# A change to a kernel

A Trainium2 kernel in Tile. Each change is traced through the code before it is run; then its result is given, and at the end why.

## The inputs

From the reference program:

~~~python
D_MODEL = 1024
BATCH = 1
SEQ = 1024
DEPTH = 1
GDN_HEADS = 4
GDN_DK = 128
GDN_DV = 128
GDN_CONV = 4
GDN_CHUNK = 64
MLSTM_HEADS = 4
MLSTM_DK = 128
MLSTM_DV = 128
MLSTM_CHUNK = 64
NSA_HEADS = 8
NSA_GROUPS = 2
NSA_HPG = NSA_HEADS // NSA_GROUPS
NSA_DH = 64
CMP_BLOCK = 32
CMP_STRIDE = 16
SEL_BLOCK = 64
SEL_TOPN = 4
WINDOW = 512
Q_BLOCK = 128
REL_BUCKETS = 32
REL_MAX_DIST = 128
N_BRANCH = 3
BRANCH_W = 512
D_FF = -(-8 * D_MODEL // (3 * 256)) * 256
PLE_DIM = 256
EPS = 1e-6
NEG = -1e30
FORCE_SCORE = 1e4
IN_SIZES = [
    GDN_HEADS * GDN_DK, GDN_HEADS * GDN_DK, GDN_HEADS * GDN_DV, GDN_HEADS * GDN_DV, GDN_HEADS, GDN_HEADS,
    MLSTM_HEADS * MLSTM_DK, MLSTM_HEADS * MLSTM_DK, MLSTM_HEADS * MLSTM_DV, MLSTM_HEADS * MLSTM_DV, MLSTM_HEADS, MLSTM_HEADS,
    NSA_HEADS * NSA_DH] + [NSA_GROUPS * NSA_DH] * 6 + [NSA_HEADS * 3, N_BRANCH * D_MODEL]
D_IN = sum(IN_SIZES)
kernel_name = "hybrid_gdn_mlstm_nsa_block"
~~~

The reference program's inputs, by name, type and shape:

~~~text
x: float32 [1, 1024, 1024]
p: float32 [1, 1, 1024, 256]
rel_bias: float32 [32, 8]
norm_mix: float32 [1, 1024]
w_in: float32 [1, 1024, 8488]
conv_w: float32 [1, 4, 1536]
gdn_a_log: float32 [1, 4]
gdn_dt_bias: float32 [1, 4]
gdn_norm: float32 [1, 128]
mlstm_b_i: float32 [1, 4]
mlstm_b_f: float32 [1, 4]
mlstm_norm: float32 [1, 128]
nsa_q_norm: float32 [1, 64]
nsa_k_norm: float32 [1, 3, 64]
nsa_cmp_pe: float32 [1, 2, 32, 64]
nsa_w_cmp: float32 [1, 2, 32, 64, 64]
w_branch: float32 [1, 3, 512, 1024]
w_out: float32 [1, 1024, 1024]
norm_ffn: float32 [1, 1024]
w_ffn_in: float32 [1, 1024, 5632]
w_ffn_out: float32 [1, 2816, 1024]
norm_ple: float32 [1, 1024]
w_ple_gate: float32 [1, 1024, 1024]
w_ple_proj: float32 [1, 256, 1024]
~~~

## The kernel

This version passes the check below. Parts that the changes do not touch are left out, as marked.

~~~python
import math
from contextlib import ExitStack
import numpy as np
import concourse.bass as bass
import concourse.tile as tile
from concourse import mybir
from concourse._compat import with_exitstack
from concourse.ap import AP
F32 = mybir.dt.float32
F32R = mybir.dt.float32r
I32 = mybir.dt.int32
AF = mybir.ActivationFunctionType
OP = mybir.AluOpType
AX = mybir.AxisListType
P = 128
S = 1024
D = 1024
NT = S // P
KC = D // P
DFF = 2816
NFP = DFF // 256
W_BUFS = 4, 5
NORM_LAG = 6.0
A_BUFS = {"u": 8, "x": 6, "c": 10}
B_BUFS = 10
L_BUFS = 71
ATT_RATE = 3.8
ATT_POOL = ()
MG_ATT = 10
U_AT = 9
X_PARTS = 2
COMBINE_LAG = 8.0
GATES_AHEAD = 4
X_AHEAD = 4
EPS = 1e-6
NEG = -1e30
BIG = 1e9
_CONST_COLS = {}
_SETUP_COLS = {}
def _bucket(dist):
    d = np.maximum(dist, 0)
    df = np.maximum(d, 1).astype(np.float64)
    large = 16 + np.floor(np.log(df / 16) / math.log(8.0) * 16 + 1e-9 * (d > 16)).astype(np.int64)
    large = np.minimum(large, 31)
    return np.where(d < 16, d, large)
def _constants():
    f = np.float32
    cols, early = [], []
    def add(name, a, setup=False):
        a = np.asarray(a, f).reshape(P, -1)
        to, at = (early, _SETUP_COLS) if setup else (cols, _CONST_COLS)
        at[name] = (sum(c.shape[1] for c in to), a.shape[1])
        to.append(a)
    m = np.arange(P)
    add("ident", np.eye(P))
    add("flip", np.eye(P)[::-1], True)
    same = (m[:, None] // 64) == (m[None] // 64)
    add("blk", same)
    add("tri", same & (m[:, None] <= m[None]), True)
    sel = np.zeros((P, 4, P))
    sel[:64, 0] = 1
    sel[64:, 1] = 1
    sel[63, 2] = 1
    sel[127, 3] = 1
    add("sel", sel, True)
    j = m[:, None] % 64
    i = np.arange(64)[None]
    add("stacki", j == i)
    add("cmask", np.where(i >= j, 0.0, NEG))
    def lev(r, c, s):
        return (r // (2 * s) == c // (2 * s)) & ((r // s) % 2 == 0) & ((c // s) % 2 == 1)
# ... lines 72 to 76 left out
    add("far", far)
    t = np.arange(S).reshape(NT, P).T
    cur = t // 64
    jj = np.arange(16)[None, None]
# ... lines 81 to 86 left out
    def onehot(dist, shift):
        b = _bucket(dist)
        o = np.zeros((33, dist.size), f)
        o[b.ravel(), np.arange(dist.size)] += 1.0
        if shift:
            o[31] -= 1.0
        neg = dist.ravel() < 0
        o[:32, neg] = 0.0
        o[32] = np.where(neg, NEG, 0.0)
        return o
    y = np.arange(384)
    near = onehot(255 - y, True)
    b, q = np.meshgrid(np.arange(16), np.arange(128), indexing="ij")
    cmp_ = onehot(992 - (16 * q + b), False)
    return np.concatenate(cols, 1), np.concatenate(early, 1), np.concatenate([near, cmp_], 1)
_C128, _CSET, _C33 = _constants()
def _rows(w):
    return w.reshape(-1, P, w.shape[1]).transpose(1, 0, 2)
_MG = ([0, 1, 2], [3, 4, 5], [6, 7], [8, 9], [10, 11])
def _blocks(w_in, w_branch, w_out, w_ffn_in, w_ffn_out, w_ple_gate, w_ple_proj):
    out = []
    def cols(w, *cs):
        out.append(np.concatenate([_rows(w[:, c:c + n]) for c, n in cs], 2).reshape(P, -1))
    out.append(w_ple_proj.reshape(2, P, D).transpose(1, 0, 2).reshape(P, -1))
    rows = np.zeros((D, 256), w_in.dtype)
    for dst, src, n in ((0, 2048, 4), (4, 4108, 4), (8, 2052, 4), (12, 4104, 4), (16, 5392, 24)):
        rows[:, dst:dst + n] = w_in[:, src:src + n]
    cols(rows, (0, 256))
    def gates(b):
        cols(w_in, (5416 + 256 * b, 256))
    for h in range(4):
        c = 128 * h
        cols(w_in, (c, 128), (512 + c, 128))
# ... lines 120 to 128 left out
    for b in _MG[4]:
        gates(b)
    wc = w_branch[2].reshape(2, 4, 64, D).transpose(1, 0, 2, 3).reshape(512, D)
    for w in (w_branch[0], w_branch[1], wc):
        cols(w, (0, 512))
# ... lines 134 to 157 left out
    chan = [a[n].reshape(8, P).T for n in ("norm_mix", "norm_ffn", "norm_ple")]
# ... lines 159 to 175 left out
_CH = {"mix": (0, 8), "ffn": (8, 8), "ple": (16, 8), "conv": (24, 48), "gdn": (72, 1), "mls": (73, 1),
       "pe": (74, 64), "rowb": (138, 1)}
def bc(ap, shape):
    return ap.to_broadcast(list(shape))
_HALF = range(0, 4), range(4, 8)
class Trunk:
    def __init__(self, ctx, tc, x, p, w, relb, chan, rowp, wcmp, c128, cset, c33, out, dbg=None):
        self.tc, self.nc, self.ctx = tc, tc.nc, ctx
        self.x, self.p, self.w, self.relb, self.chan_d, self.rowp_d = x, p, w, relb, chan, rowp
        self.wcmp, self.c128_d, self.cset_d, self.c33_d, self.out = wcmp, c128, cset, c33, out
        self.dbg = dbg or {}
        self.sides = []
        self.u2 = {}
        self.pe_time, self.lagging = 0.0, []
        self.flags = set()
        self.nblk, self.keys, self.credit = 0, {}, 0.0
    def mm(self, out, lhsT, rhs, start=True, stop=True):
        self.nc.tensor.matmul(out, lhsT, rhs, start=start, stop=stop)
    def tr(self, out, in_):
        n = in_.shape[0]
        self.nc.tensor.transpose(out, in_, self.ident[:n, :n])
    def a4(self, name, dt=F32, tag="c"):
        return self.apool.tile([P, 1032], dt, tag=tag, name=name, bufs=A_BUFS[tag])
    def b2(self, name, dt=F32):
        return self.bpool.tile([P, 512], dt, tag="b", name=name, bufs=B_BUFS)
    def s2(self, name):
        return self.stage.tile([P, 512], F32, tag="s", name=name)
    def l2(self, name, dt=F32, pool=None):
        return (pool or self.late).tile([P, 512], dt, tag="l", name=name)
    def ahead(self, names, depth, load):
        queue, got = list(names), {}
        def get(name):
            while queue and (name not in got or len(got) <= depth):
                n = queue.pop(0)
                got[n] = load(n)
            return got.pop(name)
        return get
    def small(self, name, shape, dt=F32, bufs=None):
        return self.spool.tile(list(shape), dt, tag=name, name=name, **({"bufs": bufs} if bufs else {}))
    def ps(self, name, tag="sd"):
        return self.psum.tile([P, 512], F32, tag=tag, name=name, bufs=self.psbufs[tag])
    def dump(self, name, ap, col=None):
        if name in self.dbg:
            d = self.dbg[name]
            self.nc.sync.dma_start(d if col is None else d[col], ap)
    def rsqrt(self, x, tag, y=None):
        nc = self.nc
        shp = list(x.shape)
        y = y if y is not None else self.small("rsq_y" + tag, shp)
        t = self.small("rsq_t" + tag, shp)
        nc.vector.tensor_scalar(y.bitcast(I32), x.bitcast(I32), -0.5, 1597463007.0, OP.mult, OP.add)
        for _ in range(3):
            nc.vector.tensor_tensor(t, y, y, OP.mult)
            nc.vector.scalar_tensor_tensor(t, t, -0.5, x, OP.mult, OP.mult)
            nc.vector.scalar_tensor_tensor(y, t, 1.5, y, OP.add, OP.mult)
        return y
    def rsqrt_col(self, x, tag):
        nc = self.nc
        y = self.small("rsq_y" + tag, [P, 1], bufs=2)
        t = self.small("rsq_t" + tag, [P, 1], bufs=2)
        nc.vector.tensor_scalar(y.bitcast(I32), x.bitcast(I32), -0.5, 1597463007.0, OP.mult, OP.add)
        c = 1.0
        for _ in range(3):
            nc.vector.scalar_tensor_tensor(t, y, x, y, OP.mult, OP.mult)
            nc.vector.scalar_tensor_tensor(y, t, -3.0 / (c * c), y, OP.add, OP.mult)
            c = -0.5 * c ** 3
        return y, c
    def split(self, hi, lo, src, scale=None):
        nc = self.nc
        if scale is None:
            nc.scalar.activation(hi, src, AF.Copy)
            nc.vector.tensor_tensor(lo, src, hi.bitcast(F32), OP.subtract)
        else:
            nc.scalar.activation(hi, src, AF.Copy, scale=scale)
            nc.vector.scalar_tensor_tensor(lo, src, scale, hi.bitcast(F32), OP.mult, OP.subtract)
    def later(self, lag, fn):
        self.lagging.append((self.pe_time + lag, fn))
    def passed(self, us):
        self.pe_time += us
        while self.lagging and self.lagging[0][0] <= self.pe_time:
            self.lagging.pop(0)[1]()
    def advance(self, n):
        self.credit += n
        n = int(self.credit)
        self.credit -= n
        while n > 0 and self.sides:
            moved = False
            for g in list(self.sides):
                try:
                    r = next(g)
                except StopIteration:
                    self.sides.remove(g)
                    moved = True
                    continue
                if r != "wait":
                    moved = True
                    n -= 1
                    if n <= 0:
                        break
            if not moved:
                return
    def drain_sides(self):
        while self.sides:
            before = len(self.sides)
            moved = False
            for g in list(self.sides):
                try:
                    if next(g) != "wait":
                        moved = True
                except StopIteration:
                    self.sides.remove(g)
                    moved = True
            assert moved, "sides wait for each other"
    def need(self, *flags):
        while not all(f in self.flags for f in flags):
            yield "wait"
    def run_blocks(self, blocks, rate, both=0, first=None):
        nc = self.nc
        n = len(blocks)
        where = []
        for _, key, *_ in blocks:
            if key is None or key not in self.keys:
                self.keys[key] = self.nblk
                self.nblk += 1
            where.append(self.nblk - 1 if key is None else self.keys[key])
        def load(i):
            if i < n:
                self.raw[i] = []
                for q in range(4):
                    t = self.wpool.tile([P, 512], F32, tag="wraw", name="wraw", bufs=W_BUFS[0])
                    nc.sync.dma_start(t, self.w[where[i], :, q * 512:q * 512 + 512])
                    self.raw[i].append(t)
        def halve(i):
            if i < n:
                parts = self.raw.pop(i)
                if len(blocks[i]) > 2:
                    parts = blocks[i][2](parts)
                self.wsplit[i] = []
                for t in parts:
                    hi = self.wpool.tile([P, 512], F32R, tag="whi", name="whi", bufs=W_BUFS[1])
                    lo = self.wpool.tile([P, 512], F32R, tag="wlo", name="wlo", bufs=W_BUFS[1])
                    nc.scalar.activation(hi, t, AF.Copy)
                    eng = nc.vector if len(blocks[i]) == 2 and len(self.wsplit[i]) % 2 < both else nc.gpsimd
                    eng.tensor_tensor(lo, t, hi.bitcast(F32), OP.subtract)
                    self.wsplit[i].append((hi, lo))
        self.raw, self.wsplit = {}, {}
        load(0)
        if first:
            first()
            with self.tc.issue_after(self.squared):
                halve(0)
        else:
            halve(0)
        load(1)
        for i, (fn, *_) in enumerate(blocks):
            halve(i + 1)
            load(i + 2)
            for _ in fn(self.wsplit.pop(i)):
                self.advance(rate)
    @staticmethod
    def wcols(wb, kcs, kc, cs):
        o = kc * (2048 // kcs) + cs.start
        return tuple(t[:, o % 512:o % 512 + cs.stop - cs.start] for t in wb[o // 512])
    def chan_block(self, u, evac, ncols=2, kcs=KC, hfs=(0, 1), halves_first=False):
        def gen(wb):
            order = [(ct, hf) for ct in range(ncols) for hf in hfs]
            if halves_first:
                order = [(ct, hf) for hf in hfs for ct in range(ncols)]
            for ct, hf in order:
                cs = slice(ct * P, ct * P + P)
                ps = self.ps("mm", "mm")
                for kc in range(kcs):
                    uh, ul = u(kc, hf)
                    wh, wl = self.wcols(wb, kcs, kc, cs)
                    self.mm(ps, wh, uh, kc == 0, False)
                    self.mm(ps, wh, ul, False, False)
                    self.mm(ps, wl, uh, False, kc == kcs - 1)
                    if kc % 2 == 1 and kc < kcs - 1:
                        yield
                evac(ct, hf, ps)
                self.passed(kcs * 0.64)
                yield
        return gen
    def tok_block(self, u, evac, kcs=KC, nsplit=1, tts=range(NT)):
        def gen(wb):
            n = 2048 // kcs // nsplit
            for tt in tts:
                for s in range(nsplit):
                    ps = self.ps("mm", "mm")
                    cs = slice(s * n, s * n + n)
                    for kc in range(kcs):
                        uh, ul = u(kc, tt)
                        wh, wl = self.wcols(wb, kcs, kc, cs)
                        self.mm(ps[:, :n], uh, wh, kc == 0, False)
                        self.mm(ps[:, :n], uh, wl, False, False)
                        self.mm(ps[:, :n], ul, wh, False, kc == kcs - 1)
                        if kc == 3 and kcs > 4:
                            yield
                    evac(tt, s, ps)
                    self.passed(kcs * n / 800)
                    yield
        return gen
    def norm_rows(self, src, tt, xn, tag):
        nc = self.nc
        sq = self.small("nr_ssq" + tag, [P, 1], bufs=3)
        self.squared = nc.scalar.activation(xn, src, AF.Square, scale=D ** -0.5, accum_out=sq).ins
        nc.vector.tensor_scalar(sq, sq, EPS, None, OP.add)
        r, c = self.rsqrt_col(sq, "nr" + tag)
        nc.vector.tensor_scalar(xn, src, r, c, OP.mult, OP.mult)
    def to_channels(self, xns, hf, gain, name, tag="sd"):
        res = []
        for kc in range(KC):
            ps = self.ps("trx", tag)
            for q in range(4):
                self.tr(ps[:, q * P:q * P + P], xns[q][:, kc * P:kc * P + P])
            t = self.upool.tile([P, 1024], F32R, tag="u", name=name) if hf else self.a4(name, F32R, "u")
            hi, lo = t[:, 0:512], t[:, 512:1024]
            self.split(hi, lo, ps, gain[:, kc:kc + 1])
            res.append((hi, lo))
        return res
    def setup(self):
        nc = self.nc
        self.ident = self.cpool.tile([P, P], F32, name="ident")
        ch = self.cpool.tile([P, self.chan_d.shape[1]], F32, name="chan")
        self.chan = {k: ch[:, o:o + n] for k, (o, n) in _CH.items()}
        self.xts = [self.a4("xt")[:, :D] for _ in range(NT)]
        nc.scalar.dma_start(self.ident, self.c128_d[:, :P])
        for tt in range(4):
            self.fetch_x(tt)
        nc.scalar.dma_start(ch, self.chan_d)
    def fetch_x(self, tt):
        w = D // X_PARTS
        for i in range(0, D, w):
            self.nc.sync.dma_start(self.xts[tt][:, i:i + w], self.x[tt * P:tt * P + P, i:i + w])
    def setup2(self):
        nc = self.nc
        self.pts = [self.b2("pt") for _ in range(4)]
        for i in range(4):
            nc.sync.dma_start(self.pts[i][:, :].rearrange("p (t c) -> p t c", t=2),
                              self.p[256 * i:256 * i + 256].rearrange("(t p) c -> p t c", p=P))
        for tt in range(4, NT):
            self.fetch_x(tt)
        c = self.spool.tile([P, self.c128_d.shape[1] - P], F32, name="c128")
        nc.sync.dma_start(c, self.c128_d[:, P:])
        for k, (o, n) in _CONST_COLS.items():
            if k != "ident":
                setattr(self, k, c[:, o - P:o - P + n])
        self.qm = self.qm.rearrange("p (s c) -> p s c", c=64)
        c = self.a4("cset", tag="x")
        nc.sync.dma_start(c[:, :self.cset_d.shape[1]], self.cset_d)
        for k, (o, n) in _SETUP_COLS.items():
            setattr(self, k, c[:, o:o + n])
        self.selm = self.sel.rearrange("p (s c) -> p s c", c=P)
        self.uh, self.xns = {}, {}
        self.norm_x(0)
    def norm_x(self, hf):
        self.xns[hf] = []
        for tt in _HALF[hf]:
            xn = self.a4("xn", tag="x")[:, :D]
            self.norm_rows(self.xts[tt], tt, xn, "x")
            self.xns[hf].append(xn)
    def split_u(self, hf):
        self.uh[hf] = self.to_channels(self.xns.pop(hf), hf, self.chan["mix"], "u")
    def load_gains(self):
        nc = self.nc
        rp = self.b2("rowp")
        nc.sync.dma_start(rp[:, :260], bc(self.rowp_d, [P, 260]))
        coef = self.coef = self.small("coef", [P, 8])
        nc.scalar.activation(coef[:, 0:4], rp[:, 0:4], AF.Exp)
        nc.vector.tensor_scalar(coef[:, 0:4], coef[:, 0:4], -1.0, None, OP.mult)
        nc.vector.memset(coef[:, 4:8], -1.0)
        gk = self.gk = self.small("gk", [P, 3, 64])
        nc.vector.tensor_tensor(gk, rp[:, 68:260].rearrange("p (i d) -> p i d", d=64),
                                bc(rp[:, 4:68].unsqueeze(1), [P, 3, 64]), OP.mult)
        nc.vector.tensor_scalar(gk, gk, 0.125, None, OP.mult)
    def u(self, kc, hf):
        hi, lo = self.uh[hf][kc]
        return hi, lo
    def utok(self, kc, tt):
        hi, lo = self.uh[tt // 4][kc]
        s = slice((tt % 4) * P, (tt % 4) * P + P)
        return hi[:, s], lo[:, s]
    def gates_block(self):
        nc = self.nc
        rows = self.a4("gaterows", tag="x")
        bias = self.small("rowbias", [P, 1])
        def evac(ct, hf, ps):
            if hf == 0:
                self.tc.keep_in_program_order(
                    nc.vector.tensor_tensor(bias, self.chan["rowb"], self.rowscale, OP.mult))
            nc.scalar.activation(rows[:40, hf * 512:hf * 512 + 512], ps[:40], AF.Identity,
                                 bias=bias[:40], scale=self.rowscale[:40])
            if hf == 1:
                self.flags.add("rows")
        self.gaterows = rows
        return self.chan_block(self.u, evac, ncols=1)
    def gates_side(self):
        nc = self.nc
        sm = self.small
        yield from self.need("rows")
        ps = self.ps("gtr")
        for tt in range(NT):
# ... lines 478 to 485 left out
        nc.scalar.activation(az, az, AF.Exp, scale=-1.0)
# ... lines 487 to 502 left out
        ps = self.ps("gcum")
# ... lines 504 to 524 left out
        ps = self.ps("mtr")
# ... lines 526 to 533 left out
        ps = self.ps("mtr2")
# ... lines 535 to 538 left out
        ps = self.ps("msel")
# ... lines 540 to 574 left out
        nc.scalar.activation(emt, mt, AF.Exp, scale=-1.0)
# ... lines 576 to 584 left out
    def row_bcast(self, col, name):
        nc = self.nc
        d = self.b2(name + "_d")
        d3 = d[:, :].rearrange("p (t c) -> p t c", c=64)
        nc.gpsimd.tensor_tensor(d3, bc(self.stacki.unsqueeze(1), [P, NT, 64]),
                                bc(col.unsqueeze(2), [P, NT, 64]), OP.mult)
        ps = self.ps(name)
        self.mm(ps, self.blk, d)
        return ps
    def gdn_blocks(self, h):
        nc = self.nc
        st = self.gd[h] = {}
        def evac(which):
            def f(ct, hf, ps):
                n = which[ct]
                sl = slice(hf * 512, hf * 512 + 512)
                if n == "z":
                    if hf == 0:
                        st["z"] = self.a4("zs", tag="x")
                    nc.scalar.activation(st["z"][:, sl], ps, AF.Tanh, scale=0.5)
                    nc.vector.scalar_tensor_tensor(st["z"][:, sl], st["z"][:, sl], 1.0, ps, OP.add, OP.mult)
                else:
                    if hf == 0:
                        st[n] = self.a4("x" + n, tag="x")
                        nc.gpsimd.memset(st[n][:, 0:3], 0.0)
                    nc.scalar.activation(st[n][:, 3 + hf * 512:3 + hf * 512 + 512], ps, AF.Copy)
                if hf == 1:
                    self.flags.add(("g", h, n))
            return f
        return [(self.chan_block(self.u, evac("qk")), None), (self.chan_block(self.u, evac("vz")), None)]
    def conv_silu(self, xs, tap, name):
        nc = self.nc
        w = self.chan["conv"].rearrange("p (t k) -> p t k", k=4)[:, tap]
        y = self.a4(name)[:, :S]
        nc.vector.tensor_scalar(y, xs[:, 3:3 + S], w[:, 3:4], None, OP.mult)
        for k in range(3):
            nc.vector.scalar_tensor_tensor(y, xs[:, k:k + S], w[:, k:k + 1], y, OP.mult, OP.add)
        t = self.a4("ct")[:, :S]
        nc.scalar.activation(t, y, AF.Tanh, scale=0.5)
        nc.vector.scalar_tensor_tensor(y, t, 1.0, y, OP.add, OP.mult)
        return y
    def four_tr(self, src, name, tag="sd"):
        ps = self.ps(name, tag)
        for q in range(4):
            self.tr(ps[:, q * P:q * P + P], src[:, q * P:q * P + P])
        return ps
    def gdn_solve(self, h):
# ... lines 632 to 634 left out
        H = range(2)
# ... lines 636 to 643 left out
        for w, src in enumerate((kT, qT)):
# ... lines 645 to 660 left out
        for hf in H:
# ... lines 662 to 676 left out
        for hf in H:
# ... lines 678 to 682 left out
        for hf in H:
# ... lines 684 to 699 left out
        V, W = r3(self.b2("gV")), r3(self.b2("gW"))
        ps = self.ps("lev1")
# ... lines 702 to 704 left out
        for hf in H:
# ... lines 706 to 711 left out
        for e in range(1, 6):
# ... lines 713 to 715 left out
            Q = r3(self.b2("gQ"))
# ... lines 717 to 721 left out
            if e < 5:
# ... lines 723 to 727 left out
                W = W2
            V2 = r3(self.b2("gV"))
            nc.vector.tensor_tensor(V2, V, r3(ps), OP.add)
            V = V2
# ... lines 732 to 743 left out
        for hf in H:
# ... lines 745 to 747 left out
        st.update(V=V, za=za, wT=wT, vt=vt, kd=kd, qT=qT)
        self.flags.add(("gs", h))
    def gdn_scan(self, h):
# ... lines 751 to 753 left out
        H = range(2)
# ... lines 755 to 763 left out
        for tt in range(NT):
# ... lines 765 to 787 left out
        s2 = self.small("g_s2", [P, NT])
# ... lines 789 to 795 left out
        for hf in H:
# ... lines 797 to 800 left out
        for hf in H:
# ... lines 802 to 809 left out
    def mls_blocks(self, h):
        nc = self.nc
        st = self.ml[h] = {}
        def evac(which):
            def f(ct, hf, ps):
                n = which[ct]
                sl = slice(hf * 512, hf * 512 + 512)
                if hf == 0:
                    st[n] = self.a4("m" + n, tag="x")
                if n == "o":
                    nc.scalar.activation(st[n][:, sl], ps, AF.Tanh, scale=0.5)
                else:
                    nc.scalar.activation(st[n][:, sl], ps, AF.Copy, scale=128 ** -0.5 if n == "k" else 1.0)
                if hf == 1:
                    self.flags.add(("m", h, n))
            return f
        return [(self.chan_block(self.u, evac("qk")), None), (self.chan_block(self.u, evac("vo")), None)]
    def mls_side(self, h):
        nc = self.nc
        st = self.ml[h]
        H = range(2)
# ... lines 831 to 837 left out
        E = self.b2("mE")
# ... lines 839 to 842 left out
        ps = self.ps("mqk")
# ... lines 844 to 850 left out
        for hf in H:
# ... lines 852 to 857 left out
        for hf in H:
# ... lines 859 to 861 left out
        C = self.small("mC", [P, 129], bufs=2)
        nc.gpsimd.memset(C, 0.0)
        num = self.a4("mnum")[:, :].rearrange("p (t c) -> p t c", c=129)
        for tt in range(NT):
            ops = self.ps("mops")
            for e in range(2):
# ... lines 868 to 871 left out
                if c < 15:
# ... lines 873 to 876 left out
                    C = C2
# ... lines 878 to 886 left out
        sq = self.a4("m_sq")
# ... lines 888 to 898 left out
        for hf in H:
# ... lines 900 to 903 left out
        for hf in H:
# ... lines 905 to 916 left out
        def q_evac(g):
            def f(tt, s, ps):
                t = self.s2("nq")
                nc.vector.tensor_copy(t[:, :256], ps[:, :256])
                nc.sync.dma_start(self.nq[tt, :, 256 * g:256 * g + 256], t[:, :256])
                sq = t[:, 256:]
                nc.scalar.activation(sq, ps[:, :256], AF.Square)
                nc.vector.tensor_reduce(st["qss"][:, tt, 4 * g:4 * g + 4], sq.rearrange("p (h d) -> p h d", d=64), AX.X, OP.add)
                if tt == 7:
                    self.flags.add(("nq", g))
            return f
# ... lines 928 to 931 left out
            def f(tt, s, ps):
                sl = slice(tt * P, tt * P + P)
                nc.vector.tensor_copy(st["k" + n][:, sl], ps[:, 0:P])
                nc.scalar.activation(st["v" + n][:, sl], ps[:, P:2 * P], AF.Copy)
                sq = self.b2("nksq")[:, :P]
                nc.scalar.activation(sq, ps[:, :P], AF.Square)
                nc.vector.tensor_reduce(st["kss" + n][:, tt], sq.rearrange("p (g d) -> p g d", d=64), AX.X, OP.add)
                if tt == 7:
                    self.flags.add(("nk", n))
            return f
        def c_evac(ct, hf, ps):
            n = "kv"[ct]
            if hf == 0:
                st["c" + n] = self.a4("nc" + n, tag="x")
            nc.scalar.activation(st["c" + n][:, hf * 512:hf * 512 + 512], ps, AF.Copy)
            if hf == 1:
                self.flags.add(("nc", n))
# ... lines 949 to 951 left out
    def nsa_tables(self):
# ... lines 953 to 968 left out
        scr = self.dpool.tile([8, n], F32, name="relscr")
# ... lines 970 to 999 left out
    def nsa_load_tables(self):
        nc = self.nc
        nt = [self.a4("near") for _ in range(2)]
        ct = self.a4("cmpb", tag="x")
        for i in range(2):
            nc.sync.dma_start(nt[i][:, :1024], self.tabs[:, 1024 * i:1024 * i + 1024])
        nc.sync.dma_start(ct[:, :960], self.tabs[:, 2048:3008])
        self.near = [nt[i // 2][:, (i % 2) * 512:(i % 2) * 512 + 512] for i in range(4)]
        self.cmpb = [ct[:, 480 * i:480 * i + 480] for i in range(2)]
# ... lines 1009 to 1019 left out
        for hf in range(2):
# ... lines 1021 to 1075 left out
        sq = self.b2("ncsq")[:64, :P].rearrange("p (g d) -> p g d", d=64)
# ... lines 1077 to 1084 left out
        lo = self.b2("nclo", F32R)[:64, :P].rearrange("p (g d) -> p g d", d=64)
# ... lines 1086 to 1089 left out
        ps = self.ps("nctr")
# ... lines 1091 to 1099 left out
    def nsa_side(self):
        yield from self.nsa_compress()
        yield from self.nsa_keys("s", 1)
        yield from self.nsa_keys("w", 2)
# ... lines 1104 to 1152 left out
    def att_scores(self, br, qt, hp):
# ... lines 1154 to 1178 left out
        lo = st["lo" + br]
# ... lines 1180 to 1187 left out
        for n in range(4):
# ... lines 1189 to 1194 left out
            def scores(dst, khh, klo):
                self.mm(dst, ql, khh, True, False)
                self.mm(dst, qh, klo, False, True)
# ... lines 1198 to 1212 left out
            scores(sp2[:, :nk - cut], hh[:, ks + cut:ks + nk], lo[gp, ks + cut:ks + nk])
            def far(src, a, b, i):
                if br == "w":
                    bias = self.far[:, 384 - farw:384] if qt < 4 else self.far
                    nc.vector.tensor_tensor_reduce(pt[:, a:b], src, bias, 1.0, -3e38, OP.add, OP.max,
                                                   mx[:, n, i:i + 1])
                else:
                    nb_ = (b - a) // 64
                    nc.vector.tensor_tensor_reduce(
                        pt[:, a:b].rearrange("p (b c) -> p b c", c=64), src.rearrange("p (b c) -> p b c", c=64),
                        bc(msk[:, g, a // 64:b // 64].unsqueeze(2), [P, nb_, 64]), 1.0, -3e38, OP.add, OP.max,
                        mx[:, n, i:i + 1])
# ... lines 1225 to 1331 left out
    def mg_block(self, b, half):
        nc = self.nc
        def evac(ct, hf, ps):
            t = self.s2("mg") if b < MG_ATT or half == 0 else self.l2("mg")
            nc.scalar.activation(t, ps, AF.Tanh, scale=0.5)
            i = 2 * b + ct
            nc.sync.dma_start(self.mg[i, :, hf * 512:hf * 512 + 512], t)
        return (self.chan_block(self.u, evac, hfs=(half,)), ("mg", b))
    def load_y(self, src, scale):
        nc = self.nc
        res = {}
        for kk in range(4):
            for hf in range(2):
                t = self.l2("yld")
                nc.sync.dma_start(t, src[kk, :, hf * 512:hf * 512 + 512])
                hi, lo = self.l2("yhi", F32R), self.l2("ylo", F32R)
                self.split(hi, lo, t, scale)
                res[kk, hf] = (hi, lo)
        return res
    def branch_blocks(self):
# ... lines 1352 to 1357 left out
        ys = {}
        def load(br):
            ys[br] = self.load_y((self.ya, self.yb, self.yc)[br], nrm[:, br:br + 1] if br < 2 else None)
        def load_gate(n):
            t = self.l2("mgld")
            nc.sync.dma_start(t, self.mg[n[0], :, n[1] * 512:n[1] * 512 + 512])
            return t
        gate = self.ahead([(d, hf) for d in range(24) for hf in range(2)], GATES_AHEAD, load_gate)
        def gen_for(br, half):
            def gen(wb):
                if br == 0 and half == 0:
                    self.swap()
                if half == 0 and br < 2:
                    load(br + 1)
                y = ys[br]
                def evac(ct, hf, ps):
                    d = 4 * half + ct
                    gt = gate((8 * br + d, hf))
                    if br == 0:
                        a = acc[d, hf] = self.l2("acc")
                        nc.vector.scalar_tensor_tensor(a, gt, 1.0, ps, OP.add, OP.mult)
                    else:
                        t = self.l2("brt")
                        nc.vector.scalar_tensor_tensor(t, gt, 1.0, ps, OP.add, OP.mult)
                        a = acc[d, hf]
                        (nc.vector if br == 2 else nc.gpsimd).tensor_tensor(a, a, t, OP.add)
                    if br == 2:
                        mh, ml = self.l2("mhi", F32R), self.l2("mlo", F32R)
                        nc.scalar.activation(mh, a, AF.Copy, scale=0.5)
                        nc.vector.scalar_tensor_tensor(ml, a, 0.5, mh.bitcast(F32), OP.mult, OP.subtract)
                        self.merged[d, hf] = (mh, ml)
                        del acc[d, hf]
                yield from self.chan_block(lambda kc, hf: y[kc, hf], evac, ncols=4, kcs=4)(wb)
# ... lines 1391 to 1396 left out
    def out_blocks(self):
        nc = self.nc
        self.h = {}
        def mt(kc, tt):
            hi, lo = self.merged[kc, tt // 4]
            s = slice((tt % 4) * P, (tt % 4) * P + P)
            return hi[:, s], lo[:, s]
        def load_x(n):
            c, tt = n
            t = self.l2("xt")[:, :256]
            nc.sync.dma_start(t, self.x[tt * P:tt * P + P, c * 256:c * 256 + 256])
            return t
        xs = self.ahead([(c, tt) for hf in range(2) for c in range(4) for tt in _HALF[hf]], X_AHEAD, load_x)
        def evac(c):
            def f(tt, s, ps):
                if c == 0:
                    self.h[tt] = [self.l2("h") for _ in range(2)]
                xt = xs((c, tt))
                dst = self.h[tt][c // 2][:, (c % 2) * 256:(c % 2) * 256 + 256]
                nc.vector.tensor_tensor(dst, xt, ps[:, :256], OP.add)
                if c == 3:
                    self.norm_after(tt, "ffn")
            return f
        return [(self.tok_block(mt, evac(c), tts=_HALF[hf]), ("out", c)) for hf in range(2) for c in range(4)]
    def norm_after(self, tt, which):
        nc = self.nc
        h = self.h[tt]
        sq = self.small("na_ssq", [P, 2], bufs=3)
        xn = [self.l2("xn") for _ in range(2)]
# ... lines 1426 to 1433 left out
        if which == "ffn" and tt == NT - 1:
            self.ub = {n: [None] * 4 for n in ("B11", "B21", "B22", "T1", "T2", "T3", "T4")}
            for k in range(4):
                self.later(NORM_LAG + COMBINE_LAG * k, lambda k=k: self.ffn_combine(k))
    def to_u2(self, tt, which, xn):
        nc = self.nc
        hf, q = tt // 4, tt % 4
# ... lines 1441 to 1443 left out
        gain = self.chan[which]
# ... lines 1445 to 1452 left out
    def u2c(self, kc, hf):
        return self.u2["ffn", kc, hf]
    def u2t(self, kc, tt):
        hi, lo = self.u2["ple", kc, tt // 4]
        s = slice((tt % 4) * P, (tt % 4) * P + P)
        return hi[:, s], lo[:, s]
    def ffn_combine(self, k):
        nc = self.nc
        B = lambda k, hf: self.u2["ffn", k, hf]
        self.ub["B11"][k], self.ub["B21"][k], self.ub["B22"][k] = B(k, 0), B(k + 4, 0), B(k + 4, 1)
        def part(n, t, pool=None):
            hi, lo = self.l2("ut" + n + "h", F32R, pool), self.l2("ut" + n + "l", F32R, pool)
            nc.scalar.activation(hi, t, AF.Copy)
            nc.gpsimd.tensor_tensor(lo, t, hi.bitcast(F32), OP.subtract)
            self.ub[n][k] = hi, lo
        def whole(pair):
            t = self.l2("uw")
            nc.vector.tensor_tensor(t, pair[0].bitcast(F32), pair[1].bitcast(F32), OP.add)
            return t
# ... lines 1472 to 1482 left out
    def ffn_blocks(self):
# ... lines 1484 to 1486 left out
        def put(f, hf, t):
            hi, lo = self.l2("ahi", F32R), self.l2("alo", F32R)
            nc.scalar.activation(hi, t, AF.Copy)
            nc.gpsimd.tensor_tensor(lo, t, hi.bitcast(F32), OP.subtract)
            act[f, hf] = (hi, lo)
        def gate(ct, hf, ps):
            t = act[ct, hf] = self.l2("sil")
            nc.scalar.activation(t, ps, AF.Silu)
        def up(ct, hf, ps):
            t = act[ct, hf]
            nc.vector.tensor_tensor(t, t, ps, OP.mult)
            put(ct, hf, t)
# ... lines 1499 to 1512 left out
        def seven(f):
            def gen(wb):
                def product(n, b):
                    ps = self.ps("mm", "mm")
                    w = wb[n]
                    for k in range(4):
                        wh, wl = (t[:, k * P:k * P + P] for t in w)
                        uh, ul = self.ub[b][k]
                        self.mm(ps, wh, uh, k == 0, False)
                        self.mm(ps, wh, ul, False, False)
                        self.mm(ps, wl, uh, False, k == 3)
                    self.passed(2.56)
                    return ps
                def add(x, ps, to=None):
                    t = to if to is not None else self.l2("fc")
                    nc.vector.tensor_tensor(t, x, ps, OP.add)
                    return t
                c1 = self.l2("fc")
                nc.scalar.activation(c1, product(0, "B11"), AF.Copy)
                yield
                t2 = add(c1, product(1, "T2"))
                yield
                g0 = add(c1, product(2, "B21"), c1)
                nc.scalar.activation(g0, g0, AF.Silu)
                yield
                t3 = add(t2, product(3, "T3"))
                yield
                p5 = product(4, "T1")
                add(t2, p5, t2)
                u1 = add(t3, p5)
                yield
                add(t3, product(5, "T4"), t3)
                nc.vector.tensor_tensor(t3, t3, g0, OP.mult)
                put(f, 0, t3)
                yield
                add(t2, product(6, "B22"), t2)
                nc.scalar.activation(t2, t2, AF.Silu)
                nc.vector.tensor_tensor(t2, t2, u1, OP.mult)
                put(f, 1, t2)
                yield
            return gen
        def down(i):
            def gen(wb):
                for hf in range(2):
                    for s in range(2):
                        for tt in _HALF[hf]:
                            ps = self.ps("mm", "mm")
                            c = slice((tt % 4) * P, (tt % 4) * P + P)
                            for k in range(2):
                                ah, al = (t[:, c] for t in act[2 * i + k, hf])
                                wh, wl = wb[2 * s + k]
                                self.mm(ps, ah, wh, k == 0, False)
                                self.mm(ps, ah, wl, False, False)
                                self.mm(ps, al, wh, False, k == 1)
                            nc.vector.tensor_tensor(self.h[tt][s], self.h[tt][s], ps, OP.add)
                            if i == NFP - 1 and s == 1:
                                self.norm_after(tt, "ple")
                            self.passed(1.28)
                            yield
            return gen
        for i in range(NFP):
            if i == 0:
                blocks.append((self.chan_block(self.u2c, gate, halves_first=True), None))
                blocks.append((self.chan_block(self.u2c, up, halves_first=True), None))
            else:
                blocks.append((seven(2 * i), None, sums))
                blocks.append((seven(2 * i + 1), None, sums))
            blocks.append((down(i), None))
        return blocks
    def ple_proj_block(self):
        nc = self.nc
        pT = {}
        def prep(hf):
            for k in range(2):
                pT[k, hf] = (self.b2("pThi", F32R), self.b2("pTlo", F32R))
            for tt in _HALF[hf]:
                t = self.pts[tt // 2][:, (tt % 2) * 256:(tt % 2) * 256 + 256]
                q = tt % 4
                ps = self.ps("ptr")
                for k in range(2):
                    self.tr(ps[:, k * P:k * P + P], t[:, k * P:k * P + P])
                for k in range(2):
                    hi, lo = pT[k, hf]
                    self.split(hi[:, q * P:q * P + P], lo[:, q * P:q * P + P], ps[:, k * P:k * P + P])
        def a(k, tt):
            hi, lo = pT[k, tt // 4]
            s = slice((tt % 4) * P, (tt % 4) * P + P)
            return hi[:, s], lo[:, s]
        def evac(tt, s, ps):
            t = self.s2("pp")
            nc.scalar.activation(t, ps, AF.Copy)
            nc.sync.dma_start(self.pp[tt, :, s * 512:s * 512 + 512], t)
        def gen(wb):
            prep(0)
            self.split_u(0)
            self.norm_x(1)
            prep(1)
            for n, _ in enumerate(self.tok_block(a, evac, kcs=2, nsplit=2)(wb)):
                if n == U_AT:
                    self.split_u(1)
                    self.load_gains()
                yield
        return gen
    def ple_blocks(self):
        nc = self.nc
        def load_pp(n):
            c, tt = n
            t = self.l2("sg")
            nc.sync.dma_start(t[:, 256:], self.pp[tt, :, c * 256:c * 256 + 256])
            return t
        pps = self.ahead([(c, tt) for hf in range(2) for c in range(4) for tt in _HALF[hf]], X_AHEAD, load_pp)
        def evac(c):
            def f(tt, s, ps):
                cs = slice((c % 2) * 256, (c % 2) * 256 + 256)
                pg = pps((c, tt))
                t, pp = pg[:, :256], pg[:, 256:]
                nc.scalar.activation(t, ps[:, :256], AF.Sigmoid)
                nc.vector.tensor_tensor(t, t, pp, OP.mult)
                h = self.h[tt][c // 2][:, cs]
                nc.gpsimd.tensor_tensor(t, t, h, OP.add)
                nc.sync.dma_start(self.out[tt * P:tt * P + P, c * 256:c * 256 + 256], t)
            return f
        return [(self.tok_block(self.u2t, evac(c), tts=_HALF[hf]), ("ple", c)) for hf in range(2) for c in range(4)]
    def build(self, stages="ABCNRF"):
        nc, tc = self.nc, self.tc
        self.gd, self.ml, self.ns = {}, {}, {}
        self.cpool = self.ctx.enter_context(tc.tile_pool(name="const", bufs=1))
        self.dpool = self.ctx.enter_context(tc.tile_pool(name="scratch", bufs=1, space=bass.MemoryType.DRAM))
        self.wpool = self.ctx.enter_context(tc.tile_pool(name="weights", bufs=1))
        right = ExitStack()
        self.upool = right.enter_context(tc.tile_pool(name="u1", bufs=KC, side="right"))
        def swap():
            right.close()
            self.late2 = self.ctx.enter_context(tc.tile_pool(name="late2", bufs=2 * KC, side="right"))
        self.swap = swap
        dt = self.dpool
        self.ya = dt.tile([4, P, S], F32, name="ya")
        self.yb = dt.tile([4, P, S], F32, name="yb")
        self.pp = dt.tile([NT, P, D], F32, name="pps")
        self.yc = dt.tile([4, P, S], F32, name="yc")
        self.nq = dt.tile([NT, P, 512], F32, name="nqs")
        self.tabs = dt.tile([P, 3008], F32, name="tabs")
        self.mg = dt.tile([24, P, S], F32, name="mgs")
        MS = bass.MemoryType.PSUM
        with tc.tile_pool(name="small", bufs=1) as self.spool, tc.tile_pool(name="mix", bufs=1) as self.apool, \
                tc.tile_pool(name="halves", bufs=1) as self.bpool, tc.tile_pool(name="stage", bufs=2) as self.stage:
            self.setup()
            with tc.tile_pool(name="ps1", bufs=1, space=MS) as self.psum:
# ... lines 1661 to 1669 left out
                def side():
                    yield from self.gates_side()
                    yield from self.nsa_tables()
                    for h in range(4):
                        yield from self.gdn_solve(h)
                    for h in range(4):
                        yield from self.mls_side(h)
                    yield from self.nsa_side()
                def scans():
                    for h in range(4):
                        yield from self.gdn_scan(h)
# ... lines 1681 to 1683 left out
            with tc.tile_pool(name="ps2", bufs=1, space=MS) as self.psum:
# ... lines 1685 to 1688 left out
        with tc.tile_pool(name="small2", bufs=1) as self.spool, tc.tile_pool(name="late", bufs=L_BUFS) as self.late, \
                tc.tile_pool(name="ps3", bufs=1, space=MS) as self.psum:
# ... lines 1691 to 1693 left out
def tile_trunk(ctx, tc, *args, **kw):
    Trunk(ctx, tc, *args, **kw).build()
def kernel(**inputs):
# ... lines 1697 to 1701 left out
    for k, a in arrays.items():
        args[k[3:-5]] = nc.dram_tensor(k, a.shape, mybir.dt.from_np(a.dtype), kind="ExternalInput").ap()
    args["out"] = nc.dram_tensor("out_0_dram", (S, D), F32, kind="ExternalOutput").ap()
# ... lines 1705 to 1709 left out
~~~

## The check

Each version is built for the chip and then run in the instruction-level simulator with its race detector on. The run must end, and the outputs must be finite and agree with the reference within bounds. A version can fail by a data race, a semaphore race, a deadlock, NaN or inf, wrong values, a read of memory that it has not written, or a refusal by the build. The simulator fills memory that was never written with NaN and refuses most reads of bytes that still belong to an earlier tile. Tile gives a tile its slot at its first write; tiles of one tag take their slots in the order in which the code first writes them, while other ready work may be reordered; a deadlock over slots is found when the kernel is built.

## Change 1, to the kernel above

~~~diff
--- before.py
+++ after.py
@@ -1,5 +1,5 @@
 import math
-from contextlib import ExitStack
+from contextlib import ExitStack, contextmanager
 import numpy as np
 import concourse.bass as bass
 import concourse.tile as tile
@@ -28,7 +28,8 @@
 ATT_POOL = ()
 MG_ATT = 10
 U_AT = 9
-X_PARTS = 2
+X_PARTS = 1
+XN_POOL = ()
 COMBINE_LAG = 8.0
 GATES_AHEAD = 4
 X_AHEAD = 4
@@ -286,6 +287,17 @@
                     self.sides.remove(g)
                     moved = True
             assert moved, "sides wait for each other"
+    @contextmanager
+    def in_order(self):
+        emitted = self.nc.cur_bb.bb.instructions
+        n = len(emitted)
+        yield
+        last = {}
+        for i in list(emitted[n:]):
+            if i.engine in last:
+                self.tc.add_manual_dep(i, last[i.engine], mybir.DependencyInfo(
+                    mybir.DependencyClass.NoSync, mybir.DependencyReason.DATA), reason="in_order")
+            last[i.engine] = i.name
     def need(self, *flags):
         while not all(f in self.flags for f in flags):
             yield "wait"
@@ -319,19 +331,25 @@
                     eng.tensor_tensor(lo, t, hi.bitcast(F32), OP.subtract)
                     self.wsplit[i].append((hi, lo))
         self.raw, self.wsplit = {}, {}
+        def following(i):
+            halve(i + 1)
+            load(i + 2)
         load(0)
         if first:
+            self.starting = self.in_order()
+            self.starting.__enter__()
             first()
-            with self.tc.issue_after(self.squared):
-                halve(0)
-        else:
-            halve(0)
+        halve(0)
         load(1)
         for i, (fn, *_) in enumerate(blocks):
-            halve(i + 1)
-            load(i + 2)
+            if first and i == 0:
+                self.following = lambda: following(0)
+            else:
+                following(i)
             for _ in fn(self.wsplit.pop(i)):
                 self.advance(rate)
+            if first and i == 0:
+                self.starting.__exit__(None, None, None)
     @staticmethod
     def wcols(wb, kcs, kc, cs):
         o = kc * (2048 // kcs) + cs.start
@@ -356,7 +374,7 @@
                 self.passed(kcs * 0.64)
                 yield
         return gen
-    def tok_block(self, u, evac, kcs=KC, nsplit=1, tts=range(NT)):
+    def tok_block(self, u, evac, kcs=KC, nsplit=1, tts=range(NT), pair=False):
         def gen(wb):
             n = 2048 // kcs // nsplit
             for tt in tts:
@@ -373,26 +391,18 @@
                             yield
                     evac(tt, s, ps)
                     self.passed(kcs * n / 800)
-                    yield
+                    if s or not pair:
+                        yield
         return gen
-    def norm_rows(self, src, tt, xn, tag):
-        nc = self.nc
-        sq = self.small("nr_ssq" + tag, [P, 1], bufs=3)
-        self.squared = nc.scalar.activation(xn, src, AF.Square, scale=D ** -0.5, accum_out=sq).ins
-        nc.vector.tensor_scalar(sq, sq, EPS, None, OP.add)
-        r, c = self.rsqrt_col(sq, "nr" + tag)
-        nc.vector.tensor_scalar(xn, src, r, c, OP.mult, OP.mult)
-    def to_channels(self, xns, hf, gain, name, tag="sd"):
-        res = []
-        for kc in range(KC):
-            ps = self.ps("trx", tag)
-            for q in range(4):
-                self.tr(ps[:, q * P:q * P + P], xns[q][:, kc * P:kc * P + P])
-            t = self.upool.tile([P, 1024], F32R, tag="u", name=name) if hf else self.a4(name, F32R, "u")
-            hi, lo = t[:, 0:512], t[:, 512:1024]
-            self.split(hi, lo, ps, gain[:, kc:kc + 1])
-            res.append((hi, lo))
-        return res
+    def to_channels(self, xns, kc, gain):
+        hf = len(self.uh) - 1
+        ps = self.ps("trx")
+        for q in range(4):
+            self.tr(ps[:, q * P:q * P + P], xns[q][:, kc * P:kc * P + P])
+        t = self.upool.tile([P, 1024], F32R, tag="u", name="u") if hf else self.a4("u", F32R, "u")
+        hi, lo = t[:, 0:512], t[:, 512:1024]
+        self.split(hi, lo, ps, gain[:, kc:kc + 1])
+        self.uh[hf].append((hi, lo))
     def setup(self):
         nc = self.nc
         self.ident = self.cpool.tile([P, P], F32, name="ident")
@@ -427,15 +437,20 @@
             setattr(self, k, c[:, o:o + n])
         self.selm = self.sel.rearrange("p (s c) -> p s c", c=P)
         self.uh, self.xns = {}, {}
-        self.norm_x(0)
-    def norm_x(self, hf):
-        self.xns[hf] = []
-        for tt in _HALF[hf]:
-            xn = self.a4("xn", tag="x")[:, :D]
-            self.norm_rows(self.xts[tt], tt, xn, "x")
-            self.xns[hf].append(xn)
-    def split_u(self, hf):
-        self.uh[hf] = self.to_channels(self.xns.pop(hf), hf, self.chan["mix"], "u")
+        for i in range(2):
+            self.norm_x(i)
+    def norm_x(self, i):
+        nc = self.nc
+        sq = self.small("nr_ssqx", [P, 2], bufs=2)
+        for j in range(2):
+            self.xns[2 * i + j] = self.a4("xn", tag="x")[:, :D]
+            nc.scalar.activation(self.xns[2 * i + j], self.xts[2 * i + j], AF.Square, scale=D ** -0.5,
+                                 accum_out=sq[:, j:j + 1])
+        nc.vector.tensor_scalar(sq, sq, EPS, None, OP.add)
+        r = self.rsqrt(sq, "nr")
+        for j in range(2):
+            eng = nc.gpsimd if (i, j) in XN_POOL else nc.vector
+            eng.tensor_scalar(self.xns[2 * i + j], self.xts[2 * i + j], r[:, j:j + 1], None, OP.mult)
     def load_gains(self):
         nc = self.nc
         rp = self.b2("rowp")
@@ -1604,14 +1619,19 @@
             nc.sync.dma_start(self.pp[tt, :, s * 512:s * 512 + 512], t)
         def gen(wb):
             prep(0)
-            self.split_u(0)
-            self.norm_x(1)
-            prep(1)
-            for n, _ in enumerate(self.tok_block(a, evac, kcs=2, nsplit=2)(wb)):
-                if n == U_AT:
-                    self.split_u(1)
-                    self.load_gains()
+            for tt, _ in enumerate(self.tok_block(a, evac, kcs=2, nsplit=2, pair=True)(wb)):
+                if tt % 4 == 0:
+                    self.uh[tt // 4] = []
+                for kc in range(2 * (tt % 4), 2 * (tt % 4) + 2):
+                    self.to_channels([self.xns[4 * (tt // 4) + q] for q in range(4)], kc, self.chan["mix"])
+                if tt in (0, 1):
+                    self.norm_x(tt + 2)
+                if tt == 2:
+                    prep(1)
+                if tt == 3:
+                    self.following()
                 yield
+            self.load_gains()
         return gen
     def ple_blocks(self):
         nc = self.nc
~~~

### Trace

1. The hunks in order.
 - Import of `contextmanager`; `X_PARTS = 1` makes `fetch_x` one DMA per row tile; `XN_POOL = ()`.
 - New `in_order`: for each engine, a NoSync edge between each pair of neighbouring instructions emitted inside the window.
 - `run_blocks`: the window opens before `first()` and closes after block 0. `issue_after(self.squared)` goes. `following(0)` (`halve(1)`, `load(2)`) is handed to block 0. Tags `wraw` (4), `whi` and `wlo` (5 each).
 - `tok_block` gets `pair`, yielding only after `s == 1`.
 - `norm_rows` and the list form of `to_channels` go; `to_channels` now does one `kc`, with tags `sd` and `u`.
 - `norm_x(i)` handles two row tiles; tag `x` (6 slots), `nr_ssqx`, `rsq_ynr`, `rsq_tnr`.
 - `ple_proj_block.gen` interleaves transposes, norms, `prep(1)` and `following`; `load_gains` moves to the end.

2. Values of the new norm. Square with scale D^-0.5 and `accum_out=sq[:, j:j+1]` gives the mean square per row; EPS is added; `rsqrt` runs on [P, 2]. Its step is t = y·y, t = -0.5·t·x, y = (t + 1.5)·y, so the final multiply needs no constant, and `r[:, j:j+1]` alone is right. All of it lies in SBUF in F32, on ACT and DVE. The old `c` factor went with `rsqrt_col`. Arithmetic is clean.

3. Indices of the new loop. With `kcs=2, nsplit=2`, n = 512, and the inner `kc == 3` yield never fires, so there is one yield per tt. tt = 0 sets `uh[0]` and does kc 0, 1; tt = 3 does kc 6, 7; tt = 4 sets `uh[1]`, so `hf = len(self.uh) - 1` becomes 1; tt = 7 does kc 6, 7 of the second half. `norm_x(0)`, `norm_x(1)` write xn0 to xn3 in `setup2`; `norm_x(2)` at tt = 0 writes xn4 and xn5; `norm_x(3)` at tt = 1 writes xn6 and xn7, before their reads at tt = 4. Every name has its writer ahead of its reader.

4. Tag `b`, 10 slots: four `pts`, four `pT` from `prep(0)`, four from `prep(1)`. `prep(0)` is the last reader of `pts[0]` and `pts[1]`, so the count is 12 - 2 = 10. `rowp` comes after `prep(1)`, which ends `pts[2]` and `pts[3]`. That fits in program order.

5. Tag `x`, `A_BUFS["x"] = 6`, not changed. First writes in code order: cset, xn0, xn1, xn2, xn3 (five slots), xn4 (the sixth), then xn5. Question: what frees a slot for xn5?
 - xn0 to xn3 are each read by `self.tr(..., xns[q][:, kc * P:kc * P + P])` for every kc, so the last read is kc = 7, at tt = 3.
 - xn4 is read at tt = 4 to 7.
 - cset holds flip, tri and sel. Its printed uses inside the window are none; the readers are in omitted lines. `gates_side` begins with `need("rows")`, which only the later gates block sets.
 So xn5 must wait for the kc = 7 transposes of the first half. In the old code `split_u(0)` stood entirely before `norm_x(1)`, so program order had no such wait; now xn5 is written at tt = 0 and the freeing read is emitted at tt = 3.

6. Does that wait close into a cycle? The first write of xn5 is `nc.scalar.activation(self.xns[2 * i + j], ..., AF.Square, ...)` on ACT. `in_order` chains ACT: `add_manual_dep(i, last[i.engine], ...)` ties every later ACT instruction behind this Square. Emitted after it on ACT are the `pp` copies of tt = 1 to 3 and the `hi` activations of kc 2 to 7 and of `prep(1)`.
 PE must reach kc = 7 without any of these. PSUM tiles that PE writes after the Square and up to kc = 7, each needing an ACT read for its release:
 - `mm`: two per tt for tt = 1, 2, 3, six tiles;
 - `sd`: kc 2, 3, 4, 5, then four `ptr` from `prep(1)` at tt = 2, then kc 6, 7, ten tiles.
 Each is [P, 512] F32, one 2 KiB bank, and the Trainium skill's PSUM page gives 8 banks per partition. Whatever the hidden `psbufs`, `sd` has at most 8 slots, and tiles of one tag are first written in code order, so the ninth, kc = 6, cannot start until an ACT `hi` activation has run. That activation is behind the xn5 Square, which waits for kc = 7. The cycle is closed: Square(xn5), slot of xn0, transpose kc = 7, PSUM slot, split of kc = 2 on ACT, Square(xn5).

7. Would an early release of cset rescue it? Then xn5 takes that slot and xn6, at the end of tt = 1, is stuck instead. After it `sd` needs kc 4, 5, four `ptr`, kc 6, 7, eight tiles, and `mm` four more. With at least one bank for `mm`, at most seven are left for `sd`, so kc = 7 has none. The cycle does not depend on the unseen readers.

8. `whi`, 5 slots. `halve(0)` takes four. `following()` at tt = 3 calls `halve(1)`, whose first `hi` takes the fifth. The second needs one of block 0's `hi` tiles. With 512 columns per part, kc 0 uses parts 0 and 1 and kc 1 uses 2 and 3, and every tt through 7 reads all four. So this ACT activation waits for the tt = 7 matmuls, which use eight `mm` tiles (tt 4 to 7) evacuated by `nc.scalar.activation(t, ps, AF.Copy)`, later in the ACT chain. `mm` has at most seven banks, since `sd` needs one. This is a second cycle of the same kind. Before the change, `halve(1)` was emitted even earlier, yet no edge held the ACT copies behind it, so other ready work could pass.

9. Does the edge collection really catch these instructions? `emitted = self.nc.cur_bb.bb.instructions`, then `emitted[n:]` at exit. If that object were a copy taken at entry, the slice would be empty and no edge would exist; the scheduler could then reorder around both waits. The printed lines do not settle this, though the code is written for a live list. With the argument order read the other way, each instruction would be told to precede its predecessor, which is no better.

10. Remaining places. `wraw`: `load(1)` reuses slots freed by `halve(0)`, which is emitted before it; `load(2)` follows `halve(1)`. `self.squared` has no printed reader left. `norm_rows` has none either; part of `norm_after` is left out. `rsq_ynr` with one slot is freed by the two multiplies before the next `norm_x`. None of these adds a fault met sooner.

11. Weighing: values and indices are right, and nothing points to a race. The per-engine chain turns two ordinary slot waits into cycles: the `x` tag with nine tiles over six slots, met first at tt = 0, and `whi` at tt = 3. Both hold for every split of the 8 banks. Slots are settled at build, so the forecast is a deadlock found there; the only escape is the chain silently collecting nothing.

Verdict before the run: it deadlocks (chance of passing: 9 in 100).

### Result

The version deadlocked.

~~~text
DeadlockException: Deadlock detected!
Tile n_mx_9561 (needed by I-9562, InstMemset from kernel.py::1182) is waiting for a slot of tag 'n_mx' (without tag= or offset=, a tile's tag is its name) of pool 'small' (bufs=3); all of that tag's slots are held by n_mx_9297, n_mx_9359, n_mx_9480.
Tile n_acc_9654 (needed by I-9655, InstMemset from kernel.py::1277) is waiting for a slot of tag 'n_acc' (without tag= or offset=, a tile's tag is its name) of pool 'small' (bufs=1); all of that tag's slots are held by n_acc_9437.
Tile xn_272 (needed by I-273, InstActivation from kernel.py::447) is waiting for a slot of tag 'x' of pool 'mix' (bufs=6); all of that tag's slots are held by cset_135, xn_138, xn_140, xn_158, xn_160, xn_270.
Tile mm_345 (needed by I-346, InstMatmult from kernel.py::194) is waiting for a slot of tag 'mm' (without tag= or offset=, a tile's tag is its name) of pool 'ps1' (bufs=2); all of that tag's slots are held by mm_289, mm_299.
If the tiles on a line above must be live at the same time, raise bufs= for their tag or give some of them another tag.
  line 1725, in kernel: with tile.TileContext(nc) as tc:
~~~

## Trying a fix

Steps 5 and 6 found it: xn_272, held off by cset_135 and five xn tiles, is xn5; mm_345, behind mm_289 and mm_299 with bufs=2, closes the loop even before step 6's sd count. Step 8's whi cycle stands too and is mended here.

~~~diff
--- before.py
+++ after.py
@@ -444,5 +444,5 @@
         sq = self.small("nr_ssqx", [P, 2], bufs=2)
         for j in range(2):
-            self.xns[2 * i + j] = self.a4("xn", tag="x")[:, :D]
+            self.xns[2 * i + j] = self.a4("xn", tag="x" if i < 2 else "c")[:, :D]
             nc.scalar.activation(self.xns[2 * i + j], self.xts[2 * i + j], AF.Square, scale=D ** -0.5,
                                  accum_out=sq[:, j:j + 1])
@@ -1629,5 +1629,5 @@
                 if tt == 2:
                     prep(1)
-                if tt == 3:
+                if tt == 7:
                     self.following()
                 yield
~~~

Tag x now holds cset and xn0 to xn3, five of six. Tag c has ten slots, eight with xt; xn4 and xn5 take the two spare, xn6 and xn7 those of xt0 and xt1, freed by norm_x(0). halve(1) now follows every block 0 matmul and copy, so its whi waits point backwards. No space is added. The risk is an unseen c tile or another wait in left-out lines. Chance of passing: 83 in 100.

The patched version passed the check.

The run confirms that both slot waits now end in forced order and that the build completes with values within bounds; the patched version was not run on a chip. The tag move cures the first cycle with every chain kept. Moving `following` to tt = 7 gives up the chance to halve and load the next weights during block 0's second half. No run tested either hunk alone, so the `whi` cycle stays derived from the code.

## Why change 1 failed

Deciding rule, from the code and the message: a slot wait whose release lies behind the waiter in forced order never ends. It holds for `xn` at tt = 0 and, by the code alone, for `whi` at tt = 3.

Formerly `split_u(0)` stood wholly before `norm_x(1)`, and no such chain held the ACT copies behind `halve(1)`.

On a chip. The build stops while the instructions are being ordered, so no program exists and nothing reaches a chip.

The trace in hindsight. Step 6 decided it, with the cycle named correctly; its `sd` bound holds, but the message shows `mm` stopping sooner, likely at the third tile after the Square.

Step 8 is false in "which use eight `mm` tiles (tt 4 to 7)": part 0 is last read by tt = 7's first tile, the seventh, so "at most seven banks" alone does not close it at the second `hi`; the `bufs=2` in the message does, by the code. The patched version keeps that wait but puts its release ahead of it, by calling `following` at tt = 7, after the block's last matmul and copy.

The message's lines for `n_mx` and `n_acc` name tags that neither the change nor the patch touches; since the patched version passed, they needed no mend of their own.

Step 7's doubt about `cset` is settled: the message lists it as a holder. Step 9's is likely settled: the cycle fits a live list and a working chain.

To carry over. When a change forces per-engine program order over a window, count each tag's tiles against `bufs` and check that no release a waiting first write needs depends on that write itself, through the other engines' chains and the PSUM tags too. A release emitted later is safe if its engine can reach it without the waiting instruction.
